# A change to a kernel

A Trainium2 kernel in Tile. Each change is traced through the code before it is run; then its result is given, and at the end why.

## The inputs

From the reference program:

~~~python
D_MODEL = 1024
BATCH = 1
SEQ = 256
DEPTH = 1
HEAD_DIM = 64
SWA_HEADS = 8
SWA_KV_HEADS = 2
SWA_GROUP = SWA_HEADS // SWA_KV_HEADS
WINDOW = 128
DIFF_HEADS = 4
DIFF_VDIM = 2 * HEAD_DIM
BLOCK = 128
D_FF = 2816
CONV_WIDTH = 3
RMS_EPS = 1e-6
NEG_INF = -1e30
SWA_Q = SWA_HEADS * HEAD_DIM
SWA_KV = SWA_KV_HEADS * HEAD_DIM
DIFF_QK = DIFF_HEADS * 2 * HEAD_DIM
DIFF_V = DIFF_HEADS * DIFF_VDIM
IN_COLS = SWA_Q + 2 * SWA_KV + 2 * DIFF_QK + DIFF_V + 2 * D_MODEL
MEM_LEN = 256
CONV_CH = 512
CONV_GROUPS = 8
MOBA_HEADS = 8
MOBA_HEAD_DIM = 64
MOBA_WIDTH = MOBA_HEADS * MOBA_HEAD_DIM
MOBA_BLOCK = 256
MOBA_TOPK = 3
MOBA_QCHUNK = 16
MEM_HEADS = 4
MEM_HEAD_DIM = 128
MEM_WIDTH = MEM_HEADS * MEM_HEAD_DIM
N_BRANCH = 3
IN_SPLITS = [CONV_CH, CONV_CH, CONV_CH, MOBA_WIDTH, MOBA_WIDTH, MOBA_WIDTH, MEM_WIDTH,
             D_MODEL, D_MODEL, D_MODEL]
IN_COLS_2 = sum(IN_SPLITS)
FFN_CONV_WIDTH = 3
EPS = 1e-6
_drawn_inputs = setup_inputs
def setup_inputs(seed=0):
    out = dict(first_inputs(seed))
    for name, value in second_inputs(seed + 1).items():
        if name != "x":
            out[name + "_2"] = value
    return out
def setup_inputs(seed=0):
    import zlib
    import numpy as np
    out = dict(_drawn_inputs(seed))
    spreads = {}
    factors = {'norm1_g': 8.0,
     'swa_sinks': 10.855,
     'diff_lambda': 2.778,
     'diff_subln_g': 8.0,
     'norm2_g': 6.901,
     'conv_b': 8.0,
     'g_mix_2': 3.044,
     'b_gate_2': 8.0,
     'conv_b_2': 24.376,
     'moba_q_gain_2': 32.643,
     'moba_k_gain_2': 31.266,
     'g_mem_2': 8.0,
     'memq_gain_2': 8.0,
     'memk_gain_2': 8.0,
     'g_ffn_2': 15.069,
     'ffn_conv_b_2': 21.249}
    for name, (base, spread) in spreads.items():
        noise = np.random.default_rng([zlib.crc32(name.encode()), seed]).standard_normal(out[name].shape)
        drawn = base * np.exp(spread * noise) if base else spread * noise
        out[name] = __import__('jax').numpy.asarray(drawn.astype(out[name].dtype))
    for name, factor in factors.items():
        out[name] = (out[name] * factor).astype(out[name].dtype)
    return out
~~~

## The kernel

This version passes the check below.

~~~python
from contextlib import ExitStack
import numpy as np
import concourse.bass as bass
import concourse.tile as tile
from concourse import mybir
from concourse._compat import with_exitstack
F32 = mybir.dt.float32
F32R = mybir.dt.float32r
AF = mybir.ActivationFunctionType
ALU = mybir.AluOpType
AX = mybir.AxisListType.X
P = 128
D = 1024
S = 256
NK = D // P
DFF = 2816
NF = DFF // P
EPS = 1e-6
TPU = 8
UNIT = TPU * P
NTILES = 2096
NUNITS = NTILES // TPU
LAM_INIT = 0.2
VEC = [
    ("c", 8), ("b_ada", 48), ("norm1_g", 8), ("norm2_g", 8), ("final_g", 8),
    ("g_mix_2", 8), ("g_mem_2", 8), ("g_ffn_2", 8), ("b_gate_2", 24),
    ("conv_b", 22), ("conv_w", 66), ("conv_b_2", 4), ("conv_w_2", 12),
    ("ffn_conv_b_2", 22), ("ffn_conv_w_2", 66), ("memq_gain_2", 1),
    ("memk_gain_2", 1), ("diff_subln_g", 1), ("moba_q_gain_2", 1), ("moba_k_gain_2", 1),
]
VOFF = {}
NV = 0
for _n, _c in VEC:
    VOFF[_n] = NV
    NV += _c
class Ordered:
    def __init__(self, tc, engine):
        self.tc, self.engine, self.on = tc, engine, False
    def __getattr__(self, name):
        f = getattr(self.engine, name)
        def call(*args, **kw):
            ins = f(*args, **kw)
            if self.on:
                self.tc.keep_in_program_order(ins)
            return ins
        return call
class Weights:
    def __init__(self, act, dve, sp, dram, pool, raw_bufs, part_bufs, ahead, order):
        self.act, self.dve, self.sp, self.dram, self.pool = act, dve, sp, dram, pool
        self.raw_bufs, self.part_bufs, self.ahead = raw_bufs, part_bufs, ahead
        self.order = order
        self.nraw = 0
        self.nhigh = 0
        self.nsplit = 0
        self.raw = {}
        self.parts = {}
        self.pos = 0
        self.side = None
        self.auto = True
    def fetch(self, upto):
        while self.nraw < min(upto, NUNITS):
            t = self.pool.tile([P, UNIT], F32, tag="raw", name=f"raw{self.nraw}", bufs=self.raw_bufs)
            self.sp.dma_start(t, self.dram[self.nraw])
            self.raw[self.nraw] = t
            self.nraw += 1
    def high(self, upto, pieces=1):
        while self.nhigh < min(upto, NUNITS):
            s = self.nhigh
            self.fetch(s + 1)
            self.nhigh += 1
            hi = self.pool.tile([P, UNIT], F32R, tag="whi", name=f"whi{s}", bufs=self.part_bufs)
            lo = self.pool.tile([P, UNIT], F32R, tag="wlo", name=f"wlo{s}", bufs=self.part_bufs)
            self.parts[s] = (hi, lo)
            for c in self.pieces(pieces):
                self.act.activation(hi[:, c], self.raw[s][:, c], AF.Copy)
    def low(self, upto, pieces=1):
        while self.nsplit < min(upto, NUNITS):
            s = self.nsplit
            self.high(s + 1)
            self.nsplit += 1
            src = self.raw.pop(s)
            hi, lo = self.parts[s]
            for c in self.pieces(pieces):
                self.dve.tensor_tensor(lo[:, c], src[:, c], hi[:, c].bitcast(F32), ALU.subtract)
            if self.side is not None:
                next(self.side, None)
            if self.auto:
                self.fetch(s + 1 + self.raw_bufs)
    def split(self, upto, pieces=1):
        for s in range(self.nsplit, min(upto, NUNITS)):
            self.high(s + 1, pieces)
            self.low(s + 1, pieces)
    @staticmethod
    def pieces(n):
        return [slice(i * UNIT // n, (i + 1) * UNIT // n) for i in range(n)]
    def take(self, what, k, c0, n=1):
        for i in range(n):
            self.order.append((what, k, c0 + i * P))
        s, o = divmod(self.pos, TPU)
        assert o + n <= TPU
        self.pos += n
        self.split(s + 1 + self.ahead)
        hi, lo = self.parts[s]
        return hi[:, o * P:(o + n) * P], lo[:, o * P:(o + n) * P]
@with_exitstack
def two_blocks(ctx, tc, order, ada_order, xT, memT, vec, adaw, wst, bias8, ident_d, lam_d, sink_d, out):
    nc = tc.nc
    act, dve, pe, sp = engines = [Ordered(tc, e) for e in (nc.scalar, nc.vector, nc.tensor, nc.sync)]
    cp = ctx.enter_context(tc.tile_pool(name="cp", bufs=1))
    wp = ctx.enter_context(tc.tile_pool(name="wp", bufs=1))
    ap = ctx.enter_context(tc.tile_pool(name="ap", bufs=4))
    rp = ctx.enter_context(tc.tile_pool(name="rp", bufs=2))
    tp = ctx.enter_context(tc.tile_pool(name="tp", bufs=2))
    pp = ctx.enter_context(tc.tile_pool(name="pp", bufs=8, space=bass.MemoryType.PSUM))
    NDEF = 6
    WARM = 12
    T2K = 4
    HN = 6
    PIN1 = False
    HP = 20
    FIRST = 2
    AH = 1, 1, 1, 3, 5
    LEAD, PER, OFFS = 2, 4.0, (0, 4, 7, 10)
    RATES = 0.7, 0.7, 1
    rate = [RATES[0]]
    W = Weights(act, dve, sp, wst, wp, 6, 5, 3, order)
    uid = [0]
    def bank():
        uid[0] += 1
        return pp.tile([P, 512], F32, tag="b", name=f"b{uid[0]}")
    def act8(nm, n=S, dt=F32R):
        return ap.tile([P, NK, 258], dt, tag="act8", name=nm)[:, :, :n]
    def res(nm):
        return rp.tile([P, NK, S], F32, tag="res", name=nm)
    def row(nm):
        return tp.tile([P, S], F32, tag="row", name=nm, bufs=4)
    def tmp(nm, shape, tag, bufs=2, dt=F32):
        uid[0] += 1
        return tp.tile(shape, dt, tag=tag, name=f"{nm}{uid[0]}", bufs=bufs)
    def t1k(nm):
        return tmp(nm, [P, S], "t1k", bufs=6)
    def t2k(nm, shape=(P, 2, S)):
        return tmp(nm, list(shape), "t2k", bufs=T2K)
    def const(nm, n):
        return cp.tile([P, n], F32, name=nm)
    def halves(t):
        return t.rearrange("p (a b) -> p a b", a=2)
    def mm3(o, w, x, first, last):
        pe.matmul(o, w[0], x[0], start=first, stop=False)
        pe.matmul(o, w[0], x[1], start=False, stop=False)
        pe.matmul(o, w[1], x[0], start=False, stop=last)
    def fm_steps(o, what, c, nk, x, per=4):
        for k in range(nk):
            mm3(o, W.take(what, k, c * P), (x[0][:, k], x[1][:, k]), k == 0, k == nk - 1)
            if k % per == per - 1 and k < nk - 1:
                yield
    def fm_chunk(*args):
        for _ in fm_steps(*args):
            pass
    def out_chunks(what, x, then):
        bs = [bank()[:, :S] for _ in range(FIRST)]
        for k in range(NK):
            for c, b in enumerate(bs):
                mm3(b, W.take(what, k, c * P), (x[0][:, k], x[1][:, k]), k == 0, k == NK - 1)
        for c in range(NK):
            if c == NK - 1:
                then()
            if c >= FIRST:
                bs.append(bank()[:, :S])
                fm_chunk(bs[c], what, c, NK, x)
            yield c, bs[c]
    def fm_pairs(chunks, what, k, x):
        for i, (b, c) in enumerate(chunks):
            o = b[:, i % 2 * S:(i % 2 + 1) * S]
            wh, wl = W.take(what, k, c * P)
            skip = i % 2 == 1
            first = pe.matmul(o, wh, x[0], start=k == 0 and not skip, stop=False, skip_group_check=skip)
            if k == 0 and not skip:
                opened = first
            elif k == 0:
                tc.add_manual_dep(first.ins, opened.ins.name,
                                  mybir.DependencyInfo(mybir.DependencyClass.NoSync, mybir.DependencyReason.DATA),
                                  reason="the bank's first product clears it")
            pe.matmul(o, wh, x[1], start=False, stop=False, skip_group_check=skip)
            pe.matmul(o, wl, x[0], start=False, stop=k == NK - 1, skip_group_check=skip)
    def tm_steps(bs, what, c0, x, ks=range(NK), per=2):
        for k in ks:
            wh, wl = W.take(what, k, c0, 4)
            for t in range(2):
                sl = slice(t * P, (t + 1) * P)
                pe.matmul(bs[t], x[0][:, k, sl], wh, start=k == 0, stop=False)
                pe.matmul(bs[t], x[1][:, k, sl], wh, start=False, stop=False)
                pe.matmul(bs[t], x[0][:, k, sl], wl, start=False, stop=k == NK - 1)
            if k % per == per - 1 and k < NK - 1:
                yield
    def tm_product(what, c0, x):
        bs = [bank(), bank()]
        for _ in tm_steps(bs, what, c0, x):
            pass
        return bs
    def split_to(hi, lo, src):
        act.activation(hi, src, AF.Copy)
        dve.tensor_tensor(lo, src, hi.bitcast(F32), ALU.subtract)
    def scaled_split(hi, lo, src, col):
        act.activation(hi, src, AF.Copy, scale=col)
        dve.scalar_tensor_tensor(lo, src, col, hi.bitcast(F32), ALU.mult, ALU.subtract)
    def stt(o, a, s, b, op0, op1):
        dve.scalar_tensor_tensor(o, a, s, b, op0, op1)
    eps = const("eps", 1)
    dve.memset(eps, EPS)
    ones = const("ones", P)
    dve.memset(ones, 1.0)
    warm = const("warm", 1)
    rs = const("rs", 14)
    def table(f, after):
        act.activation(warm, after[:, 0:1], f)
    table(AF.Tanh, eps)
    cold = bank()
    for _ in range(WARM):
        pe.matmul(cold[:, :P], ones, ones, start=True, stop=True)
    mem_sb = res("mem_sb")
    x_sb = res("x_sb")
    vec_sb = const("vec_sb", NV)
    ident = const("ident", P)
    nc.scalar.dma_start(vec_sb, vec)
    nc.scalar.dma_start(ident, ident_d)
    def V(name, k=0, n=1):
        return vec_sb[:, VOFF[name] + k:VOFF[name] + k + n]
    cpool = ctx.enter_context(ExitStack())
    c_all = cpool.enter_context(tc.tile_pool(name="c", bufs=1)).tile([P, D], F32, name="c_all")
    m1 = ctx.enter_context(ExitStack())
    mp = m1.enter_context(tc.tile_pool(name="mix1", bufs=1))
    qa = mp.tile([P, 4, S], F32, name="qa")
    ka = mp.tile([P, S], F32, name="ka")
    va = mp.tile([P, 2, P], F32, name="va")
    qd = mp.tile([P, 4, S], F32, name="qd")
    kd = mp.tile([P, 4, S], F32, name="kd")
    vd = mp.tile([P, 2, 512], F32, name="vd")
    gate = mp.tile([P, 8, 2, S], F32, name="gate")
    bias_sb = mp.tile([P, 20, P], F32, name="bias_sb")
    cs = const("cs", NK)
    mod = const("mod", 48)
    landing = [gate[:, i:i + 2].rearrange("p a b c -> p (a b c)") for i in (0, 2, 4, 6)]
    landing += [t.rearrange("p a b -> p (a b)") for t in (qd, kd, vd, bias_sb[:, 0:8], bias_sb[:, 8:16])]
    NL = len(landing)
    ADA = [f for k in range(NK) for f in (8 + k, k)]
    def ada_block(f, raw):
        dve.tensor_tensor_reduce(raw, raw, c_all, 0.5, V("b_ada", f), ALU.mult, ALU.add, mod[:, f:f + 1])
    def ada_load(queue, to, f):
        queue.dma_start(to, adaw[len(ada_order)])
        ada_order.append(f)
    def load(what):
        for w in what.split():
            if w == "w":
                W.fetch(W.nraw + 1)
            elif w == "a":
                i = len(ada_order)
                ada_load(sp, landing[i % NL], ADA[i])
            else:
                i, to, src = int(w[1]), *((x_sb, xT) if w[0] == "x" else (mem_sb, memT))
                n = 4 if w[0] == "x" else 2
                sp.dma_start(to[:, n * i:n * i + n], src[:, n * i:n * i + n])
    def ada_rest(blocks, buf, queue):
        n = buf.shape[1]
        for i in range(n):
            ada_load(queue, buf[:, i], blocks[i])
        yield
        due = rate[0]
        for i, f in enumerate(blocks):
            while due < 1:
                due += rate[0]
                yield
            due -= 1
            ada_block(f, buf[:, i % n])
            if i + n < len(blocks):
                ada_load(queue, buf[:, i % n], blocks[i + n])
    def add_square(ss, src, k, scale=1.0):
        if k == 0:
            act.activation(ss, src, AF.Square, scale=scale)
        else:
            sq = t1k("sq")
            act.activation(sq, src, AF.Square, scale=scale)
            dve.tensor_tensor(ss, ss, sq, ALU.add)
    def rsqrt_mean(dst, src, n):
        act.activation(dst, src, AF.Sqrt, bias=eps[:, 0:1], scale=1.0 / n)
        dve.reciprocal(dst, dst)
    def token_sums(sums):
        b = bank()
        for i, ss in enumerate(sums):
            for t in range(2):
                pe.matmul(b[:, 2 * i + t:2 * i + t + 1], ss[:, t * P:(t + 1) * P], ones[:, 0:1],
                                 start=True, stop=True)
        return b
    def spread(b, cols):
        for t in range(2):
            pe.matmul(b[:, t * P:(t + 1) * P], cols[:, t:t + 1].to_broadcast((P, P)), ident,
                             start=True, stop=True)
    def rows_rstd(ss, nm, then):
        r, rms, b = row(nm), t1k("rms"), bank()
        pe.matmul(b[:, :S], ones, ss, start=True, stop=True)
        act.activation(rms, b[:, :S], AF.Sqrt, bias=eps[:, 0:1], scale=1.0 / D)
        table(then, rms)
        dve.reciprocal(r, rms)
        return r
    def head_norm(ps, r, nh, dst, gain):
        dh = 512 // nh
        n = [t2k("hn", (P, nh, dh)) for _ in range(2)]
        sq = [x.rearrange("p a b -> p (a b)") for x in n]
        f = tmp("hst", [P, 2, 8], "hst", bufs=1)[:, :, :nh]
        for t in range(2):
            act.activation(sq[t], ps[t], AF.Square, scale=r[:, t:t + 1])
            dve.tensor_reduce(f[:, t], n[t], AX, ALU.add)
        yield
        rsqrt_mean(f, f, dh)
        dve.tensor_tensor(f, f, r.unsqueeze(2).to_broadcast((P, 2, nh)), ALU.mult)
        for t in range(2):
            dve.tensor_tensor(n[t], ps[t].rearrange("p (a b) -> p a b", a=nh),
                              f[:, t].unsqueeze(2).to_broadcast((P, nh, dh)), ALU.mult)
        yield
        for t in range(2):
            b = bank()
            for i in range(4):
                pe.transpose(b[:, i * P:(i + 1) * P], sq[t][:, i * P:(i + 1) * P], ident)
            act.activation(dst[:, :, t * P:(t + 1) * P], b.rearrange("p (a b) -> p a b", a=4), AF.Copy, scale=V(gain))
        yield
    W.auto = False
    W.ahead = 0
    for e in engines:
        e.on = True
    load("m0 w w m1 w w m2 w w")
    mg = act8("mg_hi"), act8("mg_lo")
    kmT = cp.tile([P, 4, S], F32, name="kmT")
    vm = cp.tile([P, 2, 512], F32, name="vm")
    bk, bv = (bank(), bank()), (bank(), bank())
    G1 = const("G1", 8)
    mem_r, r1 = rs[:, 0:2], rs[:, 2:4]
    h = act8("h_hi"), act8("h_lo")
    def mem_operand(ks):
        for k in ks:
            scaled_split(mg[0][:, k], mg[1][:, k], mem_sb[:, k], V("g_mem_2", k))
    def memory_product(bs, c0, ks):
        for _ in tm_steps(bs, "w_mem_kv_2", c0, mg, ks):
            pass
    def sum_squares(src, nm, sums):
        acc = None
        for k in range(0, NK, 2):
            sq = tmp(nm, [P, 2, 384], "s3k", bufs=3)[:, :, :S]
            act.activation(sq, src[:, k:k + 2], AF.Square)
            yield
            if acc is None:
                acc = sq
            else:
                dve.tensor_tensor(acc, acc, sq, ALU.add)
        ss = t1k(nm)
        dve.tensor_tensor(ss, acc[:, 0], acc[:, 1], ALU.add)
        sums.append(ss)
        yield
    def ada_chunk(k):
        ada_block(8 + k, landing[2 * k % NL])
        dve.scalar_tensor_tensor(G1[:, k:k + 1], mod[:, 8 + k:9 + k], 1.0, V("norm1_g", k), ALU.add, ALU.mult)
        ada_block(k, landing[(2 * k + 1) % NL])
    def scaled_rows(ks):
        dve.tensor_tensor(hs[:, ks], x_sb[:, ks], r1.unsqueeze(1).to_broadcast((P, 2, S)), ALU.mult)
    def h_sum(k):
        for t in (h[0][:, k], hs[:, k]):
            act.activation(t, hs[:, k], AF.Identity, scale=G1[:, k:k + 1], bias=mod[:, k:k + 1])
    def h_low(k):
        dve.tensor_tensor(h[1][:, k], hs[:, k], h[0][:, k].bitcast(F32), ALU.subtract)
    mem_operand(range(2))
    act.activation(cs, V("c", 0, 8), AF.Tanh, scale=0.5)
    W.split(1, 2)
    stt(cs, cs, 1.0, V("c", 0, 8), ALU.add, ALU.mult)
    memory_product(bk, 0, range(2))
    W.split(2)
    mem_operand(range(2, 4))
    memory_product(bv, 512, range(2))
    load("m3 x0 x1 w w a a")
    W.split(3)
    memory_product(bk, 0, range(2, 4))
    W.split(4)
    load("w w a a")
    mem_operand(range(4, 6))
    memory_product(bv, 512, range(2, 4))
    W.split(5)
    for i in range(2):
        b = bank()
        for k in range(4):
            pe.matmul(b[:, k * P:(k + 1) * P], cs[:, 4 * i + k:4 * i + k + 1].to_broadcast((P, P)), ident,
                      start=True, stop=True)
        act.activation(c_all[:, i * 512:(i + 1) * 512], b, AF.Copy)
    memory_product(bk, 0, range(4, 6))
    sums = []
    squares = sum_squares(mem_sb, "memsq", sums)
    next(squares)
    W.split(6)
    load("w w a a")
    mem_operand(range(6, 8))
    memory_product(bv, 512, range(4, 6))
    next(squares)
    next(squares)
    W.split(7)
    load("w a a")
    memory_product(bk, 0, range(6, 8))
    table(AF.Sqrt, eps)
    next(squares)
    next(squares)
    hs = res("hs")
    for _ in sum_squares(x_sb, "xsq", sums):
        pass
    W.split(8)
    load("w")
    b = token_sums(sums)
    rsqrt_mean(rs[:, 0:4], b[:, 0:4], D)
    memory_product(bv, 512, range(6, 7))
    b = bank()
    spread(b[:, :S], r1)
    r1 = row("r1")
    act.activation(r1, b[:, :S], AF.Copy)
    scaled_rows(slice(0, 2))
    memory_product(bv, 512, range(7, 8))
    ada_chunk(0)
    W.high(10)
    h_sum(0)
    W.low(9)
    load("w a a")
    h_low(0)
    W.low(10)
    for i in (2, 4, 6):
        scaled_rows(slice(i, i + 2))
    load("w")
    km = kmT.rearrange("p (a b) c -> p a (b c)", a=2)
    for t in range(2):
        act.activation(km[:, t], bk[t], AF.Copy)
    for t in range(2):
        act.activation(vm[:, t], bv[t], AF.Copy, scale=mem_r[:, t:t + 1])
    sinks = const("sinks", 8)
    cols = [6, 7, 8, 9, 10, 11, 12, 13, 4, 5, 0, 1, 2, 3]
    banks = [bank() for _ in range(7)]
    chunks = [(banks[i // 2], c) for i, c in enumerate(cols)]
    def product(k, part=slice(0, 14)):
        fm_pairs(chunks[part], "w_in", k, (h[0][:, k], h[1][:, k]))
    ups = (10, 12, 14, 15, 17, 19, 21, 22)
    loads = ["w a a", "w", "w a a", "w", "w a a"]
    for k in range(NK):
        if k < NK - 1:
            ada_chunk(k + 1)
            W.high(ups[k + 1])
            h_sum(k + 1)
            for u in range(ups[k] + 1, ups[k + 1] + 1):
                W.low(u)
                if loads:
                    load(loads.pop(0))
                else:
                    W.auto = True
                if u == ups[k] + 1:
                    h_low(k + 1)
        else:
            side = ada_rest(list(range(16, 40)), rp.tile([P, 2, D], F32, tag="res", name="ada_buf"), sp)
            next(side)
            W.side = side
        product(k)
    assert W.auto
    sp.dma_start(sinks, sink_d.to_broadcast((P, 8)))
    sp.dma_start(bias_sb, bias8[:, 0:20])
    W.ahead = AH[3]
    for e in engines:
        e.on = False
    for i, dst in enumerate((qd[:, 0:2], qd[:, 2:4], kd[:, 0:2], kd[:, 2:4])):
        act.activation(dst, halves(banks[i]), AF.Copy)
    act.activation(ka, banks[4][:, :S], AF.Copy)
    vaf = t1k("vaf")
    act.activation(vaf, banks[4][:, S:], AF.Copy)
    for i in range(2):
        act.activation(qa[:, 2 * i:2 * i + 2], halves(banks[5 + i]), AF.Copy)
    b = bank()
    for t in range(2):
        pe.transpose(b[:, t * P:(t + 1) * P], vaf[:, t * P:(t + 1) * P], ident)
    act.activation(va, b[:, :S].rearrange("p (a b) -> p a b", a=2), AF.Copy)
    lamb = tmp("lamb", [P, 4, 64], "t1k", bufs=6)
    sp.dma_start(lamb, lam_d.to_broadcast((P, 256)).rearrange("p (a b) -> p a b", a=4))
    lam = const("lam", 4)
    lp = tmp("lp", [P, 2, 64], "t1k", bufs=6)
    dve.tensor_tensor(lp, lamb[:, 0:4:2], lamb[:, 1:4:2], ALU.mult)
    dve.tensor_reduce(lam[:, 0:2], lp, AX, ALU.add)
    act.activation(lam[:, 0:2], lam[:, 0:2], AF.Exp)
    stt(lam[:, 2:3], lam[:, 1:2], -LAM_INIT, lam[:, 0:1], ALU.add, ALU.subtract)
    sub_g = const("sub_g", 1)
    dve.tensor_scalar(sub_g, V("diff_subln_g"), 1.0 - LAM_INIT, None, ALU.mult)
    def bias(off, diag):
        return bias_sb[:, off:diag + 1:diag - off]
    QT = (slice(0, 128), slice(128, 384))
    def causal_scores(q, kk, maps):
        s = tmp("s", [P, 2, 384], "s3k", bufs=3)
        mx = tmp("mx", [P, 16], "mx", bufs=3)
        bs = bank(), bank()
        rows = slice(0, 64), slice(64, 128)
        for b, pr in zip(bs, rows):
            pe.matmul(b[:, 0:128], q[pr, 0:128], kk[pr, 0:128], start=True, stop=True)
        for b, pr in zip(bs, rows):
            pe.matmul(b[:, 128:384], q[pr, 128:256], kk[pr], start=True, stop=True)
        for m in range(2):
            b, bi = bs[m], maps[m][0]
            dve.tensor_tensor_reduce(s[:, m, 0:128], b[:, 0:128], bi[:, 1], 0.125, -3e38,
                                           ALU.add, ALU.max, mx[:, 2 * m:2 * m + 1])
            dve.tensor_tensor_reduce(halves(s[:, m, 128:384]), halves(b[:, 128:384]), bi, 0.125, -3e38,
                                           ALU.add, ALU.max, mx[:, 2 * m + 1:2 * m + 2])
        nm = mx[:, 4:8]
        if maps[0][1] is None:
            dve.tensor_scalar(nm, mx[:, 0:4], -1.0, None, ALU.mult)
        else:
            stt(nm, mx[:, 0:4], -1.0, maps[2], ALU.mult, ALU.min)
        sm = mx[:, 8:12]
        es = None if maps[0][1] is None else mx[:, 12:16]
        for m in range(2):
            for t in range(2):
                i = 2 * m + t
                act.activation(s[:, m, QT[t]], s[:, m, QT[t]], AF.Exp, bias=nm[:, i:i + 1],
                                     accum_out=sm[:, i:i + 1])
            if es is not None:
                act.activation(es[:, 2 * m:2 * m + 2], nm[:, 2 * m:2 * m + 2], AF.Exp, bias=maps[m][1])
        return s, sm, es
    def inverse(sm, es):
        if es is not None:
            dve.tensor_tensor(sm, sm, es, ALU.add)
        dve.reciprocal(sm, sm)
    def turned(p):
        b = bank()
        for i in range(3):
            pe.transpose(b[:, i * P:(i + 1) * P], p[:, i * P:(i + 1) * P], ident)
        pt = tmp("pt", [P, 384], "pt", bufs=4)
        act.activation(pt, b[:, 0:384], AF.Copy)
        return pt
    def pair_attention(q, kk, maps, v, hi, lo):
        p, rs, es = causal_scores(q, kk, maps)
        yield
        inverse(rs, es)
        for m in range(2):
            for t in range(2):
                i = 2 * m + t
                act.activation(p[:, m, QT[t]], p[:, m, QT[t]], AF.Copy, scale=rs[:, i:i + 1])
        yield
        pts = [turned(p[:, m]) for m in range(2)]
        yield
        b = bank()
        o = [b[m * 64:(m + 1) * 64] for m in range(2)]
        for m in range(2):
            pe.matmul(o[m][:, 0:256], v(m, 0), pts[m][:, 0:256], start=True, stop=False)
        for m in range(2):
            pe.matmul(o[m][:, 128:256], v(m, 1), pts[m][:, 256:384], start=False, stop=True)
        act.activation(hi, b[:, :S], AF.Copy)
        dve.tensor_tensor(lo, b[:, :S], hi.bitcast(F32), ALU.subtract)
        yield
    d_out = []
    d_ss = const("d_ss", 8)
    def diff_attention(i):
        p, rs, es = causal_scores(qd[:, i], kd[:, i], [(bias(8 + i, 13 + 2 * i), None)] * 2)
        yield
        inverse(rs, es)
        dve.tensor_scalar(rs[:, 2:4], rs[:, 2:4], lam[:, 2:3], None, ALU.mult)
        for t in range(2):
            act.activation(p[:, 0, QT[t]], p[:, 0, QT[t]], AF.Copy, scale=rs[:, t:t + 1])
            stt(p[:, 0, QT[t]], p[:, 1, QT[t]], rs[:, 2 + t:3 + t], p[:, 0, QT[t]], ALU.mult, ALU.add)
        yield
        pt = turned(p[:, 0])
        yield
        b = bank()
        v = [vd[:, t, i * P:(i + 1) * P] for t in range(2)]
        pe.matmul(b[:, 0:128], pt[:, 0:128], v[0], start=True, stop=True)
        pe.matmul(b[:, 128:256], pt[:, 128:256], v[0], start=True, stop=False)
        pe.matmul(b[:, 128:256], pt[:, 256:384], v[1], start=False, stop=True)
        o = qd[:, i].rearrange("p (a b) -> p a b", a=2)
        act.activation(o, b[:, :S].rearrange("p (a b) -> p a b", a=2), AF.Copy)
        sq = t1k("dsq")
        for t in range(2):
            act.activation(sq[:, t * P:(t + 1) * P], o[:, t], AF.Square, accum_out=d_ss[:, 2 * i + t:2 * i + t + 1])
        d_out.append(o)
        yield
    def diff_norm(hi, lo):
        rsqrt_mean(d_ss, d_ss, P)
        for i in range(4):
            for t in range(2):
                dve.tensor_scalar(d_out[i][:, t], d_out[i][:, t], d_ss[:, 2 * i + t:2 * i + t + 1], None, ALU.mult)
        yield
        for j in range(2):
            b = bank()
            for i in range(2):
                for t in range(2):
                    pe.transpose(b[:, i * S + t * P:i * S + (t + 1) * P], d_out[2 * j + i][:, t], ident)
            scaled_split(hi[:, 2 * j:2 * j + 2], lo[:, 2 * j:2 * j + 2], halves(b), sub_g[:, 0:1])
            yield
    def memory_attention(i, q, hi, lo):
        b = bank()
        for t in range(2):
            pe.matmul(b[:, t * S:(t + 1) * S], q[:, t * P:(t + 1) * P], kmT[:, i], start=True, stop=True)
        sc = P ** -0.5
        mx = tmp("mx", [P, 16], "mx", bufs=3)
        dve.tensor_reduce(mx[:, 0:2], halves(b), AX, ALU.max)
        dve.tensor_scalar(mx[:, 2:4], mx[:, 0:2], -sc, None, ALU.mult)
        p = tmp("pm", [P, 2, S], "s3k", bufs=3)
        for t in range(2):
            act.activation(p[:, t], b[:, t * S:(t + 1) * S], AF.Exp, bias=mx[:, 2 + t:3 + t], scale=sc,
                                 accum_out=mx[:, 4 + t:5 + t])
        yield
        dve.reciprocal(mx[:, 4:6], mx[:, 4:6])
        for t in range(2):
            dve.tensor_scalar(p[:, t], p[:, t], mx[:, 4 + t:5 + t], None, ALU.mult)
        yield
        b = bank()
        for kt in range(2):
            for t in range(2):
                pe.transpose(b[:, kt * S + t * P:kt * S + (t + 1) * P], p[:, t, kt * P:(kt + 1) * P], ident)
        pt = t2k("ptm")
        act.activation(pt, halves(b), AF.Copy)
        yield
        b = bank()
        for kt in range(2):
            pe.matmul(b[:, :S], vm[:, kt, i * P:(i + 1) * P], pt[:, kt], start=kt == 0, stop=kt == 1)
        act.activation(hi, b[:, :S], AF.Copy)
        dve.tensor_tensor(lo, b[:, :S], hi.bitcast(F32), ALU.subtract)
        yield
    def pipeline(units, filler, lead, period, stages):
        done = 0
        for at, i in sorted((lead + period * i + a, i) for i in range(len(units)) for a in stages):
            while done < at:
                next(filler, None)
                done += 1
            with tc.high_priority(offset=HP):
                next(units[i])
        for _ in filler:
            pass
    def rest1():
        bs = [bank(), bank()]
        yield from tm_steps(bs, "w_in", 14 * P, h, per=1)
        for t in range(2):
            act.activation(vd[:, t], bs[t], AF.Copy)
        yield
        for g in range(8):
            b = bank()
            yield from fm_steps(b[:, :S], "w_in", 18 + g, NK, h)
            yield
            yield from fm_steps(b[:, S:], "w_in", 26 + g, NK, h)
            act.activation(gate[:, g], halves(b), AF.Tanh, scale=0.5)
            yield
            if g == HN:
                yield from head_norm((km[:, 0], km[:, 1]), mem_r, 4, kmT, "memk_gain_2")
            if g == 5:
                yield from norm_d
    o = act8("o_hi"), act8("o_lo")
    norm_d = diff_norm(o[0][:, 4:8], o[1][:, 4:8])
    nsink = tmp("nsink", [P, 4, 2, 2], "nsink", bufs=1)
    dve.tensor_scalar(nsink, sinks.rearrange("p (m j) -> p j m", m=2).unsqueeze(3).to_broadcast((P, 4, 2, 2)),
                            -1.0, None, ALU.mult)
    rate[0] = RATES[1]
    units = [diff_attention(j) for j in range(4)]
    for j in range(4):
        units.append(pair_attention(qa[:, j], ka, [(bias(i, 12 + i), sinks[:, i:i + 1]) for i in (j, 4 + j)]
                                    + [nsink[:, j].rearrange("p a b -> p (a b)")],
                                    lambda m, t: va[:, t, m * 64:(m + 1) * 64], o[0][:, j], o[1][:, j]))
    for e in engines:
        e.on = PIN1
    pipeline(units, rest1(), LEAD, PER, OFFS)
    for e in engines:
        e.on = False
    rate[0] = RATES[2]
    g = act8("mg_hi"), act8("mg_lo")
    for c in range(NK):
        b = bank()
        fm_chunk(b[:, S:], "w_branch_diff", c, 4, (o[0][:, 4:], o[1][:, 4:]))
        fm_chunk(b[:, :S], "w_branch_swa", c, 4, o)
        t = gate[:, c]
        stt(t, t, 1.0, halves(b), ALU.add, ALU.mult)
        dve.tensor_tensor(t[:, 0], t[:, 0], t[:, 1], ALU.add)
        split_to(g[0][:, c], g[1][:, c], t[:, 0])
    m1.close()
    m2 = ctx.enter_context(ExitStack())
    fp = m2.enter_context(tc.tile_pool(name="ffn1", bufs=1))
    for _ in W.side:
        pass
    g1h = const("g1h", 8)
    dve.tensor_scalar(g1h, mod[:, 16:24], 0.5, None, ALU.mult)
    G2 = const("G2", 8)
    stt(G2, mod[:, 32:40], 1.0, V("norm2_g", 0, 8), ALU.add, ALU.mult)
    x1 = res("x1")
    y = act8("x1_hi", 258), act8("x1_lo", 258)
    sh = tmp("sh", [P, 8, 2], "sh", bufs=1)
    dve.tensor_copy(sh, mod[:, 24:32].unsqueeze(2).to_broadcast((P, 8, 2)))
    split_to(y[0][:, :, 256:258], y[1][:, :, 256:258], sh)
    ss1 = row("ss1")
    for c, b in out_chunks("w_out", g, lambda: table(AF.Sqrt, ss1)):
        stt(x1[:, c], b, g1h[:, c:c + 1], x_sb[:, c], ALU.mult, ALU.add)
        scaled_split(y[0][:, c, :S], y[1][:, c, :S], x1[:, c], G2[:, c:c + 1])
        add_square(ss1, x1[:, c], c)
    def conv3(o, pad, w, j, n, bias):
        c1, c2 = t1k("c1"), t1k("c2")
        act.activation(c1, pad[:, 2:258], AF.Identity, scale=V(w, 2 * n + j), bias=bias)
        stt(c2, pad[:, 1:257], V(w, n + j), c1, ALU.mult, ALU.add)
        stt(o, pad[:, 0:256], V(w, j), c2, ALU.mult, ALU.add)
    wsum = const("wsum", NF)
    dve.tensor_tensor(wsum, V("conv_w", 0, NF), V("conv_w", NF, NF), ALU.add)
    dve.tensor_tensor(wsum, wsum, V("conv_w", 2 * NF, NF), ALU.add)
    def up_products(j, what, x, n):
        ba, bg = bank(), bank()
        if j == 0:
            for k in range(NK):
                for b, c in ((ba, j), (bg, NF + j)):
                    mm3(b[:, :n], W.take(what, k, c * P), (x[0][:, k], x[1][:, k]), k == 0, k == NK - 1)
        else:
            fm_chunk(ba[:, :n], what, j, NK, x)
            fm_chunk(bg[:, :n], what, NF + j, NK, x)
        return ba, bg
    def up_finish(j, ba, bg, r, fn, bname, wname, shift, hid):
        pad = tmp("pad", [P, 258], "pad", bufs=2)
        bias = V(bname, j)
        if shift:
            act.activation(pad[:, 0:2], ba[:, 256:258], AF.Copy, scale=-1.0)
            bb = tmp("bb", [P, 1], "bb", bufs=3)
            stt(bb, ba[:, 256:257], wsum[:, j:j + 1], bias, ALU.mult, ALU.add)
            bias = bb[:, 0:1]
        else:
            nc.gpsimd.memset(pad[:, 0:2], 0.0)
        if r is None:
            act.activation(pad[:, 2:258], ba[:, :S], AF.Copy)
            gv = bg[:, :S]
        else:
            dve.tensor_tensor(pad[:, 2:258], ba[:, :S], r, ALU.mult)
            gv = t1k("g")
            dve.tensor_tensor(gv, bg[:, :S], r, ALU.mult)
        cv, hv = t1k("cv"), t1k("h")
        conv3(cv, pad, wname, j, NF, bias)
        act.activation(cv, cv, fn)
        if shift:
            stt(hv, gv, bg[:, 256:257], cv, ALU.add, ALU.mult)
        else:
            dve.tensor_tensor(hv, gv, cv, ALU.mult)
        split_to(hid[0][:, j], hid[1][:, j], hv)
    hid = fp.tile([P, NF, S], F32R, name="hid_h"), fp.tile([P, NF, S], F32R, name="hid_l")
    n2 = act8("n2_hi"), act8("n2_lo")
    for j in range(NF):
        if j < NDEF:
            ba, bg = up_products(j, "w_up", y, 258)
            if j == 0:
                r2 = rows_rstd(ss1, "r2", AF.Gelu)
            up_finish(j, ba, bg, r2, AF.Gelu, "conv_b", "conv_w", True, hid)
            if j < 2:
                for k in range(4 * j, 4 * j + 4):
                    t, n = t1k("n"), t1k("n")
                    dve.tensor_tensor(t, x1[:, k], r2, ALU.mult)
                    act.activation(n, t, AF.Identity, scale=G2[:, k:k + 1], bias=mod[:, 24 + k:25 + k])
                    split_to(n2[0][:, k], n2[1][:, k], n)
        else:
            ba, bg = up_products(j, "w_up", n2, S)
            up_finish(j, ba, bg, None, AF.Gelu, "conv_b", "conv_w", False, hid)
        if j == NDEF + 1:
            buf = ap.tile([P, NK, 258], F32, tag="act8", name="ada_buf2").rearrange("p a b -> p (a b)")
            rate[0] = 0.5
            W.side = ada_rest(list(range(40, 48)), buf[:, :2 * D].rearrange("p (a b) -> p a b", a=2), nc.gpsimd)
    for _ in W.side:
        pass
    x2 = res("x2")
    fg = const("fg", 8)
    dve.tensor_tensor(fg, V("final_g", 0, 8), V("g_mix_2", 0, 8), ALU.mult)
    z = act8("x2_hi"), act8("x2_lo")
    s1, s2 = row("s1"), row("s2")
    for c in range(NK):
        b = bank()
        if c == 7:
            table(AF.Sqrt, s1)
        fm_chunk(b[:, :S], "w_down", c, NF, hid)
        stt(x2[:, c], b[:, :S], mod[:, 40 + c:41 + c], x1[:, c], ALU.mult, ALU.add)
        scaled_split(z[0][:, c], z[1][:, c], x2[:, c], fg[:, c:c + 1])
        add_square(s1, x2[:, c], c)
        add_square(s2, x2[:, c], c, V("final_g", c))
    m2.close()
    cpool.close()
    m3 = ctx.enter_context(ExitStack())
    mp = m3.enter_context(tc.tile_pool(name="mix2", bufs=1))
    qT = mp.tile([P, 4, S], F32, name="qT")
    kT = mp.tile([P, 4, S], F32, name="kT")
    qm = mp.tile([P, 4, S], F32, name="qm")
    v2 = mp.tile([P, 2, 512], F32, name="v2")
    cvo = mp.tile([P, 4, S], F32R, name="cvh"), mp.tile([P, 4, S], F32R, name="cvl")
    gate = mp.tile([P, 24, S], F32, name="gate2")
    mask = mp.tile([P, 2, P], F32, name="mask")
    sp.dma_start(mask, bias8[:, 20:22])
    bgh = const("bgh", 24)
    dve.tensor_scalar(bgh, V("b_gate_2", 0, 24), 0.5, None, ALU.mult)
    bq = tm_product("w_in_2", 3072, z)
    rt = rs[:, 8:14]
    bt = token_sums([s1, s2])
    def both(dst1, dst2, src1, src2):
        rsqrt_mean(dst1, src1, D)
        dve.tensor_tensor(dst2, src2, dst1, ALU.mult)
        dve.tensor_tensor(dst2, dst2, dst1, ALU.mult)
        rsqrt_mean(dst2, dst2, D)
    both(rt[:, 0:2], rt[:, 2:4], bt[:, 0:2], bt[:, 2:4])
    dve.tensor_tensor(rt[:, 4:6], rt[:, 2:4], rt[:, 0:2], ALU.mult)
    def turn2(ps, nh, dst, gain):
        u = head_norm(ps, rt[:, 4:6], nh, dst, gain)
        next(u)
        next(u)
        return u
    turns = turn2(bq, 4, qm, "memq_gain_2")
    X2 = res("X2")
    bs = tm_product("w_in_2", 1536, z)
    b = bank()
    spread(b[:, :S], rt[:, 0:2])
    spread(b[:, S:], rt[:, 2:4])
    rf1, rf2 = row("rf1"), row("rf2")
    act.activation(rf1, b[:, :S], AF.Copy)
    act.activation(rf2, b[:, S:], AF.Copy)
    for c in range(NK):
        stt(X2[:, c], x2[:, c], V("final_g", c), rf1, ALU.mult, ALU.mult)
    next(turns)
    turns = turn2(bs, 8, qT, "moba_q_gain_2")
    bs = tm_product("w_in_2", 2048, z)
    n2 = act8("n3_hi"), act8("n3_lo")
    for k in range(NK):
        n = t1k("n")
        stt(n, X2[:, k], V("g_mix_2", k), rf2, ALU.mult, ALU.mult)
        split_to(n2[0][:, k], n2[1][:, k], n)
    next(turns)
    turns = turn2(bs, 8, kT, "moba_k_gain_2")
    bs = tm_product("w_in_2", 2560, z)
    next(turns)
    for t in range(2):
        act.activation(v2[:, t], bs[t], AF.Copy, scale=rt[:, 4 + t:5 + t])
    def rest2():
        for i in range(4):
            b = bank()
            for j, c0 in ((0, 4), (1, 8)):
                yield from fm_steps(b[:, j * S:(j + 1) * S], "w_in_2", c0 + i, NK, n2)
                if j == 0:
                    yield
            cc = t1k("cc")
            act.activation(cc, b[:, :S], AF.Copy)
            pad = tmp("pad", [P, 258], "pad", bufs=2)
            nc.gpsimd.memset(pad[:, 0:2], 0.0)
            dve.tensor_tensor(pad[:, 2:258], b[:, S:], cc, ALU.mult)
            cv = t1k("cv")
            conv3(cv, pad, "conv_w_2", i, 4, V("conv_b_2", i))
            yield
            b = bank()
            yield from fm_steps(b[:, :S], "w_in_2", i, NK, n2)
            yv = t1k("y")
            dve.tensor_tensor(yv, b[:, :S], cv, ALU.mult)
            split_to(cvo[0][:, i], cvo[1][:, i], yv)
            yield
        for g in range(12):
            b = bank()
            for j in range(2):
                yield from fm_steps(b[:, j * S:(j + 1) * S], "w_in_2", 28 + 2 * g + j, NK, n2)
                if j == 0:
                    yield
            for j in range(2):
                i = 2 * g + j
                act.activation(gate[:, i], b[:, j * S:(j + 1) * S], AF.Tanh, scale=0.5, bias=bgh[:, i:i + 1])
            yield
    o = act8("o2_hi"), act8("o2_lo")
    units = [memory_attention(j, qm[:, j], o[0][:, 4 + j], o[1][:, 4 + j]) for j in range(4)]
    for j in range(4):
        units.append(pair_attention(qT[:, j], kT[:, j], [(mask, None)] * 2,
                                    lambda m, t, j=j: v2[:, t, j * P + m * 64:j * P + (m + 1) * 64],
                                    o[0][:, j], o[1][:, j]))
    pipeline(units, rest2(), 1, 7, (0, 3, 5, 7))
    g = act8("mg2_hi"), act8("mg2_lo")
    for c in range(NK):
        b, b2 = bank(), bank()
        fm_chunk(b[:, :S], "w_br_conv_2", c, 4, cvo)
        fm_chunk(b[:, S:], "w_br_mem_2", c, 4, (o[0][:, 4:], o[1][:, 4:]))
        fm_chunk(b2[:, :S], "w_br_moba_2", c, 4, o)
        ts = []
        for i, src in ((0, b[:, :S]), (2, b[:, S:]), (1, b2[:, :S])):
            t = t1k("m")
            stt(t, gate[:, 8 * i + c], 1.0, src, ALU.add, ALU.mult)
            ts.append(t)
        dve.tensor_tensor(ts[0], ts[0], ts[1], ALU.add)
        dve.tensor_tensor(ts[0], ts[0], ts[2], ALU.add)
        split_to(g[0][:, c], g[1][:, c], ts[0])
    m3.close()
    m4 = ctx.enter_context(ExitStack())
    fp = m4.enter_context(tc.tile_pool(name="ffn2", bufs=1))
    x3 = res("x3")
    y = act8("x3_hi"), act8("x3_lo")
    ss2 = row("ss2")
    for c, b in out_chunks("w_o_2", g, lambda: table(AF.Sqrt, ss2)):
        stt(x3[:, c], b, 0.5, X2[:, c], ALU.mult, ALU.add)
        scaled_split(y[0][:, c], y[1][:, c], x3[:, c], V("g_ffn_2", c))
        add_square(ss2, x3[:, c], c)
    hid = fp.tile([P, NF, S], F32R, name="hid2_h"), fp.tile([P, NF, S], F32R, name="hid2_l")
    n2 = act8("n4_hi"), act8("n4_lo")
    for j in range(NF):
        if j < NDEF:
            ba, bg = up_products(j, "w_up_2", y, S)
            if j == 0:
                r4 = rows_rstd(ss2, "r4", AF.Silu)
            up_finish(j, ba, bg, r4, AF.Silu, "ffn_conv_b_2", "ffn_conv_w_2", False, hid)
            if j < 2:
                for k in range(4 * j, 4 * j + 4):
                    n = t1k("n")
                    stt(n, x3[:, k], V("g_ffn_2", k), r4, ALU.mult, ALU.mult)
                    split_to(n2[0][:, k], n2[1][:, k], n)
        else:
            ba, bg = up_products(j, "w_up_2", n2, S)
            up_finish(j, ba, bg, None, AF.Silu, "ffn_conv_b_2", "ffn_conv_w_2", False, hid)
    for c in range(NK):
        b = bank()
        fm_chunk(b[:, :S], "w_down_2", c, NF, hid)
        ov = t1k("o")
        dve.tensor_tensor(ov, b[:, :S], x3[:, c], ALU.add)
        sp.dma_start(out[:, c], ov)
    m4.close()
    assert W.pos == NTILES, W.pos
def _bias():
    i = np.arange(P)[:, None]
    off, diag = i + P - np.arange(P)[None], i - np.arange(P)[None]
    off, diag = off.astype(np.float32), diag.astype(np.float32)
    none = np.float32(-1e30)
    b = np.zeros((P, 22, P), np.float32)
    for h in range(8):
        b[:, h] = np.where(off < P, -(2.0 ** -(h + 1)) * off, none)
        b[:, 12 + h] = np.where(diag >= 0, -(2.0 ** -(h + 1)) * diag, none)
    for h in range(4):
        b[:, 8 + h] = -(2.0 ** (-2 * (h + 1))) * off
    b[:, 21] = np.where(diag >= 0, 0.0, none)
    return b * np.float32(8.0)
def _columns(inp):
    cols = []
    for name, n in VEC:
        a = np.asarray(inp[name]).reshape(-1)
        if a.size == 64:
            a = np.concatenate([a, a])
        cols.append(a.reshape(n, P).T)
    return np.ascontiguousarray(np.concatenate(cols, axis=1))
def kernel(**inputs):
    import concourse.bacc as bacc
    from concourse.bass_utils import run_bass_kernel_spmd
    inp = {k: np.asarray(v) for k, v in inputs.items()}
    f32 = mybir.dt.float32
    def fm(a):
        return np.ascontiguousarray(a.reshape(S, NK, P).transpose(2, 1, 0))
    nc = bacc.Bacc("TRN2", target_bir_lowering=False, num_devices=1)
    arrays, args = {}, []
    def give(name, a):
        a = np.ascontiguousarray(a)
        arrays[name] = a
        args.append(nc.dram_tensor(name, a.shape, f32, kind="ExternalInput").ap())
    stream = np.zeros((NUNITS, P, UNIT), np.float32)
    give("in_x_dram", fm(inp["x"][0]))
    give("in_mem_dram", fm(inp["mem_2"][0]))
    give("in_vec_dram", _columns(inp))
    give("in_ada_dram", np.zeros((6 * NK, P, D), np.float32))
    give("in_w_dram", stream)
    give("in_bias_dram", _bias())
    give("in_ident_dram", np.eye(P, dtype=np.float32))
    give("in_lam_dram", inp["diff_lambda"][0].reshape(1, 256))
    give("in_sink_dram", inp["swa_sinks"][0].reshape(1, 8))
    out = nc.dram_tensor("out_0_dram", (P, NK, S), f32, kind="ExternalOutput").ap()
    order, ada_order = [], []
    with tile.TileContext(nc) as tc:
        two_blocks(tc, order, ada_order, *args, out)
    w_in = inp["w_in"][0]
    heads = np.concatenate([np.r_[j * 64:j * 64 + 64, (4 + j) * 64:(4 + j) * 64 + 64] for j in range(4)])
    mats = {n: inp[n][0] for n in ("w_branch_diff", "w_out", "w_up", "w_down")}
    mats["w_in"] = np.concatenate([w_in[:, :512][:, heads], w_in[:, 512:]], axis=1)
    mats["w_branch_swa"] = inp["w_branch_swa"][0][heads]
    for n in ("w_mem_kv_2", "w_in_2", "w_br_conv_2", "w_br_moba_2", "w_br_mem_2", "w_o_2", "w_up_2", "w_down_2"):
        mats[n] = inp[n]
    packed = arrays["in_w_dram"]
    for i, (n, k, c0) in enumerate(order):
        b, o = divmod(i, TPU)
        packed[b][:, o * P:(o + 1) * P] = mats[n][k * P:(k + 1) * P, c0:c0 + P]
    assert sorted(ada_order) == list(range(6 * NK))
    for i, f in enumerate(ada_order):
        arrays["in_ada_dram"][i] = inp["w_ada"][0][:, f * P:(f + 1) * P].T
    r = run_bass_kernel_spmd(nc, [arrays], core_ids=[0])
    got = r.results[0]["out_0_dram"]
    return np.ascontiguousarray(got.transpose(2, 1, 0).reshape(1, S, D))
~~~

## The check

Each version is built for the chip and then run in the instruction-level simulator with its race detector on. The run must end, and the outputs must be finite and agree with the reference within bounds. A version can fail by a data race, a semaphore race, a deadlock, NaN or inf, wrong values, a read of memory that it has not written, or a refusal by the build. The simulator fills memory that was never written with NaN and refuses most reads of bytes that still belong to an earlier tile. Tile gives a tile its slot at its first write; tiles of one tag take their slots in the order in which the code first writes them, while other ready work may be reordered; a deadlock over slots is found when the kernel is built. The race detector takes semaphore waits and drains, with what follows from them, as order. Queue order serves between TensorE's matmuls and transposes, except in the row-tile case below; on another engine it does not order a compute instruction's write after an earlier compute instruction's read, whatever the distance. It also counts as data races, when nothing orders them, two engines on one PSUM bank and 32-partition quadrant, reads included; two matmuls from different row tiles of one tiling mode into one bank and quadrant; and two Pool instructions in which different Q7 cores both read or both write the same 16 partitions, the cores being counted from each operand's start partition. A wait on an engine's compute instruction covers its earlier compute instructions. Most reads of SBUF or PSUM bytes last written under another tensor's name are refused, padding included.

## Change 1, to the kernel above

~~~diff
--- before.py
+++ after.py
@@ -309,6 +309,7 @@
         f = tmp("hst", [P, 2, 8], "hst", bufs=1)[:, :, :nh]
         for t in range(2):
             act.activation(sq[t], ps[t], AF.Square, scale=r[:, t:t + 1])
+            act.on = False
             dve.tensor_reduce(f[:, t], n[t], AX, ALU.add)
         yield
         rsqrt_mean(f, f, dh)
@@ -389,28 +390,22 @@
                       start=True, stop=True)
         act.activation(c_all[:, i * 512:(i + 1) * 512], b, AF.Copy)
     memory_product(bk, 0, range(4, 6))
+    mem_operand(range(6, 8))
+    hs = res("hs")
     sums = []
-    squares = sum_squares(mem_sb, "memsq", sums)
-    next(squares)
+    for _ in sum_squares(x_sb, "xsq", sums):
+        pass
+    table(AF.Sqrt, eps)
     W.split(6)
     load("w w a a")
-    mem_operand(range(6, 8))
     memory_product(bv, 512, range(4, 6))
-    next(squares)
-    next(squares)
+    b = token_sums(sums)
+    rsqrt_mean(r1, b[:, 0:2], D)
     W.split(7)
     load("w a a")
     memory_product(bk, 0, range(6, 8))
-    table(AF.Sqrt, eps)
-    next(squares)
-    next(squares)
-    hs = res("hs")
-    for _ in sum_squares(x_sb, "xsq", sums):
-        pass
     W.split(8)
     load("w")
-    b = token_sums(sums)
-    rsqrt_mean(rs[:, 0:4], b[:, 0:4], D)
     memory_product(bv, 512, range(6, 7))
     b = bank()
     spread(b[:, :S], r1)
@@ -428,6 +423,11 @@
     for i in (2, 4, 6):
         scaled_rows(slice(i, i + 2))
     load("w")
+    sums = []
+    for _ in sum_squares(mem_sb, "memsq", sums):
+        pass
+    b = token_sums(sums)
+    rsqrt_mean(mem_r, b[:, 0:2], D)
     km = kmT.rearrange("p (a b) c -> p a (b c)", a=2)
     for t in range(2):
         act.activation(km[:, t], bk[t], AF.Copy)
@@ -642,6 +642,7 @@
             act.activation(gate[:, g], halves(b), AF.Tanh, scale=0.5)
             yield
             if g == HN:
+                act.on = True
                 yield from head_norm((km[:, 0], km[:, 1]), mem_r, 4, kmT, "memk_gain_2")
             if g == 5:
                 yield from norm_d
~~~

### Trace

Step 1. The hunks, in order.
- `head_norm`: `act.on = False` is added after the first `AF.Square` of the loop over `t`. It touches only the pinning flag of the ScalarE wrapper.
- Prologue: `mem_operand(range(6, 8))` moves before `W.split(6)`. `hs = res("hs")` (tag "res", 2 bufs) and the x squares (tag "s3k", 3 bufs, and "t1k") move up. The memory squares leave this place. `token_sums(sums)` now makes one pair of columns, and `rsqrt_mean(r1, b[:, 0:2], D)` writes `rs[:, 2:4]`.
- After `for i in (2, 4, 6): scaled_rows(...)` and `load("w")`: `sum_squares(mem_sb, ...)`, `token_sums` and `rsqrt_mean(mem_r, b[:, 0:2], D)` are added, writing `rs[:, 0:2]`.
- `rest1`: `act.on = True` is set before the `head_norm` of `km` at g == HN == 6.

Step 2. The head_norm flag. The pipeline over `rest1()` runs with `e.on = PIN1`, which is False. At g == 6 `act.on` becomes True; the next call through `act` is normally the Square for t = 0, which is kept in order, after which the flag is False again. No yield lies between setting the flag and that Square. In `turn2` the flag is already False. One pinned instruction has its inputs, `km` and `mem_r`, written far earlier, so nothing here waits backwards.

Step 3. Moved `mem_operand(range(6, 8))`. It reads `mem_sb[:, 6:8]`, filled by `load("m3 x0 x1 w w a a")`, which is printed earlier. It writes `mg[0][:, 6:8]` and `mg[1][:, 6:8]`, first used by `memory_product(bk, 0, range(6, 8))`, later in the code. The writers precede the readers.

Step 4. Moved x squares. `x_sb` halves come by "x0" and "x1" in that same load, before the new place. `sum_squares` writes four "s3k" tiles (k = 0, 2, 4, 6), one of which is `acc`. With 3 bufs, the fourth waits for the release of the second, which the DVE add performs at once after it; `acc` stays live to the end. That is 3 live at most: acc, one being added, one being squared. It closes on the bufs=3 in the `tmp` call.

Step 5. `r1` before its spread. `sums` has one entry, so `token_sums` fills `b[:, 0:2]`, and `rsqrt_mean(r1, b[:, 0:2], D)` reads just those columns. `r1` is still `rs[:, 2:4]` there; it is rebound to a row only at `r1 = row("r1")`. `spread(b[:, :S], r1)` comes after, so the values match the former columns 2 and 3. `table(AF.Sqrt, eps)` moving only changes when a warm-up runs.

Step 6. The slots of tag "res". `rp` is opened with `bufs=2` and `res` uses tag "res". The first tile written is `mem_sb` ("m0"), the second is `x_sb` ("x0"). `hs` is the third. `x_sb` is read as late as `stt(x1[:, c], b, g1h[:, c:c + 1], x_sb[:, c], ...)`, so its slot is not available for `hs`. The slot has to be that of `mem_sb`.

Question: when may `mem_sb` be released? A release depends on all accessors of the tile. Before the change the last accessors were `mem_operand(range(6, 8))` and the fourth Square of the memory, both written before `scaled_rows(slice(0, 2))`. In the old code `next(squares)` is called five times, and the four Squares have been issued by the fourth; so the release came before the first write of `hs`.

The place of the `hs = res("hs")` line itself is immaterial, since the slot is taken at the first write.

Step 7. The new order. The first write of `hs` is

`dve.tensor_tensor(hs[:, ks], x_sb[:, ks], r1.unsqueeze(1)..., ALU.mult)` with ks = 0:2.

After it, on ScalarE, come `W.high(10)` and `h_sum(0)`, which reads `hs[:, 0]`:

`act.activation(t, hs[:, k], AF.Identity, scale=G1..., bias=mod...)`.

Only later come the memory Squares, `act.activation(sq, src[:, k:k + 2], AF.Square)` with src = `mem_sb`, for k = 0, 2, 4, 6. These are accessors of `mem_sb`, so its release waits for them.

Step 8. Could the scheduler lift those Squares ahead of `h_sum(0)`? They depend only on `mem_sb` and on "s3k" slots, so data would allow the first of them. But the prologue runs inside `for e in engines: e.on = True`, and is unpinned only at the `e.on = False` loop after `assert W.auto`. In that stretch every call through `act` runs `self.tc.keep_in_program_order(ins)`. The body of that method is not printed; its name says ScalarE instructions keep the order of the code. So the Squares stand behind `h_sum(0)` on ScalarE.

Step 9. The cycle, followed round.
- `scaled_rows(slice(0, 2))` on DVE needs a "res" slot, hence the release of `mem_sb`.
- That release needs the four memory Squares on ScalarE.
- Those are held behind `h_sum(0)` on ScalarE by the pinned order.
- `h_sum(0)` needs `hs[:, 0]` from `scaled_rows(slice(0, 2))`.

DVE closes it a second way: the memory adds, `dve.tensor_tensor(acc, acc, sq, ALU.add)`, are pinned behind `scaled_rows`, and the fourth Square needs an "s3k" buffer that the first add frees. No third "res" buffer exists to break the cycle.

Step 10. Remaining places. `mem_r` is written by the new `rsqrt_mean(mem_r, ...)` before `act.activation(vm[:, t], bv[t], AF.Copy, scale=mem_r[:, t:t + 1])`, so its read is covered. The extra bank of the second `token_sums` joins `bk` and `bv`, making five live of eight, before the seven of `banks`; `bv` is released by the `vm` copies, while `bk` stays for `head_norm`. Live at the `banks` line are then bk's 2 and up to 6 more, whereas `banks` asks for 7 as the old code did. A count of 2 + 7 = 9 exceeds 8, so it needs resolving: `km` is a view of `kmT`, and the copies `act.activation(km[:, t], bk[t], AF.Copy)` move `bk` to SBUF; `head_norm` gets `km`, not `bk`. The sentence above about `bk` staying is therefore wrong; both pairs are released and 7 of 8 remain.

Step 11. Weighing. Values, operands and PSUM hold up. The slot cycle over tag "res" does not depend on timing: it is fixed by the pinned program order and two buffers, so it is expected on every schedule and while the build allocates slots, before any simulation. The forecast is a deadlock found at build. The residual doubt is the unprinted body of `keep_in_program_order`.

Verdict before the run: it deadlocks (chance of passing: 4 in 100).

### Result

The version deadlocked.

~~~text
DeadlockException: Deadlock detected!
Tile hs_269 (needed by I-348, InstTensorTensor from kernel.py::42) is waiting for a slot of tag 'res' of pool 'rp' (bufs=2); all of that tag's slots are held by mem_sb_93, x_sb_94.
Tile raw14_367 (needed by I-368, InstDMACopy from kernel.py::42) is waiting for a slot of tag 'raw' of pool 'wp' (bufs=6); all of that tag's slots are held by raw10_288, raw11_290, raw12_315, raw13_335, raw8_215, raw9_217.
If the tiles on a line above must be live at the same time, raise bufs= for their tag or give some of them another tag.
  line 960, in kernel: with tile.TileContext(nc) as tc:
~~~

## Trying a fix

Step 9 names this cycle: hs_269, first written by I-348, waits for the "res" slot held by mem_sb_93; x_sb_94 holds the other. The raw14_367 wait (I-368) follows behind it. The late memory Squares must precede scaled_rows(slice(0, 2)); their sums and root may stay late.

~~~diff
--- before.py
+++ after.py
@@ -405,4 +405,7 @@
     load("w a a")
     memory_product(bk, 0, range(6, 8))
+    sums = []
+    for _ in sum_squares(mem_sb, "memsq", sums):
+        pass
     W.split(8)
     load("w")
@@ -424,7 +427,4 @@
         scaled_rows(slice(i, i + 2))
     load("w")
-    sums = []
-    for _ in sum_squares(mem_sb, "memsq", sums):
-        pass
     b = token_sums(sums)
     rsqrt_mean(mem_r, b[:, 0:2], D)
~~~

All readers of mem_sb now precede the first write of hs, so two "res" slots serve. The x sums and r1 still come first, and mem_r is still computed late. The three "s3k" buffers recycle through pinned adds written beside their Squares; one "t1k" tile of six lives longer. Bank demand is unchanged, and W.low(9) can again free raw8. The remaining risk is the lone pinned Square in head_norm or a race that the deadlock hid. Chance of passing: 90 in 100.

The patched version passed the check.

The pass confirms that two "res" slots serve once the memory Squares precede `hs`; it was not run on a chip. The patch cures the fault. The x sums, `r1` and the late `token_sums` and `rsqrt_mean` for `mem_r` stay as the change set them. It gives up the late Squares: they stand again ahead of `W.split(8)` and the `r1` copy. The `head_norm` flag passed along with the rest and was not tested alone.

## Why change 1 failed

The message shows the first half of the rule: a third tile of a tag with `bufs=2` must wait until a holder is released. The second half is how Tile works: a release depends on all accessors of the tile. `x_sb` is read until the `x1` update, so the slot of `hs` has to come from `mem_sb`. Before the change, five `next(squares)` calls put every Square of `mem_sb` ahead of the first write of `hs`, and the pinned order could close no cycle.

On a chip. The build stops while the instructions are being ordered, so no program exists and nothing reaches a chip.

The trace in hindsight. The forecast before the run was right. Step 9 decided it, on steps 6 to 8.

Step 10 is false at "both pairs are released and 7 of 8 remain": with `bk`, `bv` and the `token_sums` bank released, all 8 are free and `banks` takes 7. It corrected its own earlier "`bk` stays for `head_norm`".

Step 8 rested on the unprinted body of `keep_in_program_order`; the deadlock agrees with the reading. The raw14 line was not foreseen, but is a consequence. The pass of the patched version, which keeps the early `mem_operand(range(6, 8))` and the early x squares, bears out steps 3 and 4. No second fault showed.

To carry over. When reads of a tile are moved later in a stretch pinned to program order, count the tag's bufs and the longer-lived holders, and find the next tile that needs the slot. None of the moved reads may have to wait, through the pinned order, data or another slot, for that tile's first write. Keeping every access ahead of that write in the code is the plain way to be sure. A read written after it closes a cycle only if something makes the read wait for the write.
